# A change to a kernel

A Trainium2 kernel in raw Bass for eight cores. Each change is traced through the code before it is run; then its result is given, and at the end why.

## The inputs

From the reference program:

~~~python
D_MODEL = 1024
BATCH = 4
SEQ = 8192
DEPTH = 2
A_WIDTH = D_MODEL // 2
CONV_WIDTH = 3
B_WIDTH = D_MODEL // 2
POOL_WINDOWS = (2, 4, 8, 16)
B_GROUPS = len(POOL_WINDOWS)
B_GROUP_DIM = B_WIDTH // B_GROUPS
EVEN_IN = 4 * A_WIDTH + 2 * B_WIDTH
EVEN_MIX = A_WIDTH + B_WIDTH
C_WIDTH = D_MODEL
C_HEADS = 8
C_HEAD_DIM = C_WIDTH // C_HEADS
CHUNK = 128
ODD_IN = 3 * C_WIDTH
N_EVEN = (DEPTH + 1) // 2
N_ODD = DEPTH // 2
EPS = 1e-6
def setup_inputs(seed: int = 0) -> dict:
    key = jax.random.key(seed)
    ks = jax.random.split(key, 16)
    f32 = jnp.float32
    nrm = lambda k, shape, s: jax.random.normal(k, shape, f32) * s
    return {
        "x": nrm(ks[0], (BATCH, SEQ, D_MODEL), 1.0),
        "pre_norm": 1.0 + nrm(ks[1], (DEPTH, D_MODEL), 0.05),
        "post_norm": 1.0 + nrm(ks[2], (DEPTH, D_MODEL), 0.05),
        "even_w_in": nrm(ks[3], (N_EVEN, D_MODEL, EVEN_IN), D_MODEL ** -0.5),
        "even_conv_w": nrm(ks[4], (N_EVEN, CONV_WIDTH, A_WIDTH), CONV_WIDTH ** -0.5),
        "even_pool_w": nrm(ks[5], (N_EVEN, B_GROUPS, B_GROUP_DIM, B_GROUP_DIM), B_GROUP_DIM ** -0.5),
        "even_pool_scale": 1.0 + nrm(ks[6], (N_EVEN, B_WIDTH), 0.1),
        "even_w_out": nrm(ks[7], (N_EVEN, EVEN_MIX, D_MODEL), EVEN_MIX ** -0.5),
        "odd_w_in": nrm(ks[8], (N_ODD, D_MODEL, ODD_IN), D_MODEL ** -0.5),
        "odd_ln_g": 1.0 + nrm(ks[9], (N_ODD, C_WIDTH), 0.05),
        "odd_ln_b": nrm(ks[10], (N_ODD, C_WIDTH), 0.02),
        "odd_w_s": nrm(ks[11], (N_ODD, C_HEADS, CHUNK, CHUNK), CHUNK ** -0.5),
        "odd_b_s": 1.0 + nrm(ks[12], (N_ODD, C_HEADS, CHUNK), 0.1),
        "odd_w_out": nrm(ks[13], (N_ODD, C_WIDTH, D_MODEL), C_WIDTH ** -0.5),
    }
~~~

## The kernel

This version passes the check below. Parts that the changes do not touch are left out, as marked.

~~~python
import numpy as np
import concourse.bass as bass
import concourse.mybir as mybir
from concourse.bass_utils import run_bass_kernel_spmd
from contextlib import ExitStack
F32 = mybir.dt.float32
BF16 = mybir.dt.bfloat16
AF = mybir.ActivationFunctionType
ALU = mybir.AluOpType
NCORES = 8
D = 1024
T = 512
NT = 8
NB = 2 * NT
HAL = 16
EPS = 1e-6
RD = 1.0 / 32
NA = 112
NA2 = 256
RING = 6
NPE = 2
def layer_of(k):
    return 0 if k < NT else 1
def _order():
    st = [("ldp", 0, 0), ("ldp", 0, 1), ("ldp", 0, 2), ("ldp", 0, 3), ("ldp", -1, 0),
# ... lines 26 to 30 left out
    for k in range(NB):
        p, n = k - 1, k + 1
        last = n == NB
        def nxt(*kinds):
            return [] if last else [(kind, n, i) for kind, i in kinds]
        def prv(*kinds):
            return [] if p < 0 else [(kind, p, i) for kind, i in kinds]
        head = []
        if k >= 2:
            head += [("st", k - 2, 3)]
        head += nxt(("ldp", 2), ("ldp", 3))
        mid1 = prv(("st", 0), ("ldr", 2))
        mid2 = prv(("st", 1), ("ldr", 3))
        mid2 += [("ldr", k, 0), ("ldr", k, 1)]
        if k + 2 < NB:
            mid2 += [("ldp", k + 2, 0), ("ldp", k + 2, 1)]
        mid3 = prv(("st", 2))
        if k == 1:
            head = [("ldr", 0, 0), ("ldr", 0, 1), ("ldp", 2, 0), ("ldp", 2, 1), ("ldp", 2, 2), ("ldp", 2, 3)]
        def out(u):
            return prv(("out", u), ("pvar", u))
        if k == 0:
# ... lines 53 to 58 left out
            st += [("A", 0, 3), ("sq", 1, 2), ("var", 1, 2), ("A", -1, 3), ("tr", 1, 0), ("tr", 1, 1), ("B", -1, 2)]
            st += [("sq", 1, 3), ("var", 1, 3), ("pre", 1, 2), ("fold", 0, 3), ("pre", 1, 3), ("conv", 0, 3), ("B", 0, 2), ("tr", 1, 2)]
            st += [("tr", 1, 3), ("late", 0, 2), ("B", -1, 3), ("B", 0, 3)]
        elif k == 1:
            st += head
            st += [("A", k, 0), ("B", k, 0), ("out", p, 0), ("pvar", p, 0), ("conv", k, 0), ("pst", p, 0)] + mid1
            st += [("A", k, 1)] + nxt(("sq", 0), ("sq", 1)) + [("conv", k, 1), ("out", p, 1), ("pvar", p, 1)]
            st += [("pst", p, 1)] + mid2 + [("B", k, 1)] + nxt(("ssum", 0), ("var", 0), ("sq", 2))
            st += [("A", k, 2)] + nxt(("sq", 3), ("pre", 0), ("pre", 1)) + [("out", p, 2), ("pvar", p, 2), ("conv", k, 2)]
            st += [("pst", p, 2)] + mid3 + nxt(("tr", 0)) + [("B", k, 2)] + nxt(("ssum", 1), ("var", 1), ("tr", 1))
            st += [("A", k, 3)] + nxt(("pre", 2), ("pre", 3), ("tr", 2), ("tr", 3), ("gm", 0))
            st += [("out", p, 3), ("pvar", p, 3), ("conv", k, 3), ("pst", p, 3), ("B", k, 3)]
        elif layer_of(k) == 0:
            st += head
            st += [("A", k, 0)] + nxt(("sq", 0), ("sq", 1))
            st += [("B", k, 0)] + prv(("out", 0)) + nxt(("ssum", 0), ("var", 0)) + prv(("pvar", 0)) + [("conv", k, 0)]
            st += prv(("pst", 0)) + mid1
            st += [("A", k, 1)] + nxt(("pre", 0), ("pre", 1)) + [("conv", k, 1)]
            st += prv(("out", 1), ("pvar", 1)) + nxt(("sq", 2)) + prv(("pst", 1)) + mid2
            if k == 2:
                st += [("mask", 2, 0)]
            if k == NT - 1:
                st += [("wuz", k, h) for h in range(3)]
            st += [("B", k, 1)] + nxt(("sq", 3), ("tr", 0))
            st += [("A", k, 2)] + nxt(("ssum", 1), ("var", 1), ("tr", 1))
            st += prv(("out", 2), ("pvar", 2)) + [("conv", k, 2)] + [("setup1", 2, 0), ("setup2", 2, 0)] * (k == 2)
            st += prv(("pst", 2)) + mid3 + nxt(("pre", 2), ("pre", 3)) + [("B", k, 2)]
            if k == NT - 1:
                st += [("wuz", k, h) for h in range(3, 6)]
            st += [("A", k, 3)] + nxt(("tr", 2), ("tr", 3), ("gm", 0))
            st += prv(("out", 3), ("pvar", 3)) + [("conv", k, 3)] + prv(("pst", 3)) + [("B", k, 3)]
            if k == 2:
                st += [("wv", 2, 0)]
            if k == NT - 1:
                st += [("wuz", k, 6), ("wuz", k, 7)]
        elif k == NT:
            st += head
            st += [("V", k, 0), ("vn", k, 0), ("V", k, 1), ("vn", k, 1), ("V", k, 2), ("vn", k, 2)]
            st += [("out", p, 0), ("pvar", p, 0), ("pst", p, 0)] + mid1
            st += [("V", k, 3), ("vn", k, 3)] + nxt(("sq", 0)) + [("H", k, 0), ("out", p, 1), ("pvar", p, 1)] + nxt(("sq", 1))
            st += [("S", k, 0), ("yh", k, 0), ("pst", p, 1)] + mid2 + [("wout1", k, 0)]
            st += [("S", k, 1), ("H", k, 1), ("yh", k, 1), ("wout1", k, 1)] + nxt(("sq", 2))
            st += [("S", k, 2), ("H", k, 2), ("yh", k, 2), ("wout1", k, 2)] + nxt(("ssum", 0), ("var", 0), ("sq", 3))
            st += [("out", p, 2), ("pvar", p, 2)] + nxt(("pre", 0), ("pre", 1)) + [("pst", p, 2)] + mid3 + [("wout1", k, 3)]
            st += [("S", k, 3), ("H", k, 3), ("yh", k, 3)] + nxt(("tr", 0), ("ssum", 1), ("var", 1))
            st += [("S", k, 4), ("H", k, 4), ("yh", k, 4)] + nxt(("tr", 1), ("pre", 2), ("pre", 3))
            st += [("S", k, 5), ("H", k, 5), ("yh", k, 5)] + nxt(("tr", 2))
            st += [("out", p, 3), ("pvar", p, 3)] + nxt(("tr", 3), ("gm", 0)) + [("pst", p, 3)]
            st += [("S", k, 6), ("H", k, 6), ("yh", k, 6)]
            st += [("S", k, 7), ("H", k, 7), ("yh", k, 7)]
        else:
            st += head
            st += [("V", k, 0), ("vn", k, 0)] + nxt(("sq", 0))
            st += [("V", k, 1), ("vn", k, 1)] + nxt(("sq", 1))
            st += [("out", p, 0), ("pvar", p, 0), ("pst", p, 0)] + mid1 + [("V", k, 2), ("vn", k, 2)]
            st += [("V", k, 3), ("vn", k, 3)] + nxt(("ssum", 0), ("var", 0)) + [("out", p, 1), ("pvar", p, 1)]
            st += [("H", k, 0), ("pst", p, 1)] + mid2 + [("S", k, 0), ("yh", k, 0)] + nxt(("pre", 0))
            st += [("S", k, 1), ("H", k, 1), ("yh", k, 1)] + nxt(("pre", 1))
            st += [("S", k, 2), ("H", k, 2), ("yh", k, 2)] + nxt(("tr", 0), ("sq", 2))
            st += [("out", p, 2), ("pvar", p, 2)] + nxt(("tr", 1), ("sq", 3)) + [("pst", p, 2)] + mid3
            st += [("ldr", k, 2), ("ldr", k, 3)] * last
            st += [("S", k, 3), ("H", k, 3), ("yh", k, 3)] + nxt(("ssum", 1), ("var", 1))
            st += [("S", k, 4), ("H", k, 4), ("yh", k, 4)] + nxt(("pre", 2))
            st += [("S", k, 5), ("H", k, 5), ("yh", k, 5)] + nxt(("pre", 3), ("tr", 2))
            st += ([("out", p, 3), ("pvar", p, 3)] + nxt(("tr", 3), ("gm", 0)) + [("pst", p, 3)]) * (not last)
            st += [("S", k, 6), ("H", k, 6), ("yh", k, 6)]
            st += [("S", k, 7), ("H", k, 7), ("yh", k, 7)]
    k = NB - 1
# ... lines 127 to 130 left out
ORDER = _order()
def _numbered(kinds):
    return {s: n + 1 for n, s in enumerate(s for s in ORDER if s[0] in kinds)}
def build_nc():
    TOK = NT * T
# ... lines 136 to 145 left out
    win0_d = dt("win0", [20, 128, 8, 128], F32, kind="ExternalInput").ap()
    wxp_d = dt("wxp", [4, 128, D], F32, kind="ExternalInput").ap()
    winv_d = dt("winv", [D, D], F32, kind="ExternalInput").ap()
    winz_d = dt("winz", [16, 128, 8, 128], F32, kind="ExternalInput").ap()
    wout_d = [dt(f"wout{l}", [D, D], F32, kind="ExternalInput").ap() for l in range(2)]
    x1_d = dt("x1", [TOK, D], F32, kind="Internal").ap()
    out_d = dt("out", [TOK, D], F32, kind="ExternalOutput").ap()
    es = ExitStack()
    with es:
        def sb(name, shape, dtype):
            return es.enter_context(nc.sbuf_tensor(name, shape, dtype))
        def ps(name, shape, dtype):
            return es.enter_context(nc.psum_tensor(name, shape, dtype))
        def sem(name):
            return es.enter_context(nc.semaphore(name))
# ... lines 161 to 178 left out
        edge = sb("edge", [128, 4 * HAL], F32)
        vbuf = sb("vbuf", [128, 4, D], BF16)
        tmpo = [sb(f"tmpo{i}", [128, D], F32) for i in range(2)]
        gpo = sb("gpo_sb", [128, 2, D], F32)
        cst = sb("cstA", [128, NA], F32)
        cst2 = sb("cst2_sb", [128, NA2], F32)
        onesf = sb("onesf", [128, 128], F32)
        cterm = sb("cterm", [128, 8, 128], F32)
        wsT = sb("wsT_bf", [128, 8, 128], BF16)
        plw = sb("plw_bf", [128, 4, 128], BF16)
        identb = sb("identb", [128, 128], BF16)
        small = sb("small", [128, 354], F32)
        psG = [ps(f"psG{i}", [128, 2 * 512], F32) for i in range(3)]
        psO = ps("psO", [128, D], F32)
        s_cst, s_blk, s_wst, s_bsb, s_plw = [
            sem(n) for n in ("cst_in", "blk_in", "wst_in", "bsb_in", "plw_in")]
        s_gpo = [sem(f"gpo{l}_in") for l in range(2)]
        s_ld = [sem(f"ring_in{i}") for i in range(RING)]
        s_st = [sem(f"stored{i}") for i in range(RING)]
        s_w0 = [sem(f"w0_{i}_in") for i in range(12)]
        s_wo0 = [sem(f"wout0_{q}_in") for q in range(4)]
        s_wo1 = sem("wout1_in")
        s_wv = sem("wv_in")
        s_wxp = [sem(f"wxp{j}_in") for j in range(4)]
        s_wz = [sem(f"wz{h}_in") for h in range(8)]
        g_eps, s_half, s_warm, s_ones, s_zero, s_rcnt, s_ident, s_masked, s_rows, s_cterm = [
            sem(n) for n in ("pool_eps", "half_done", "warm_done", "ones_done", "zeroed", "rcnt_done", "ident_done", "masked", "rowsums", "cterm_done")]
        p_tr, p_ch, p_ss, p_fold, p_v, p_sv, p_out = [
            sem(n) for n in ("pe_tr", "pe_chunk", "pe_ss", "pe_fold", "pe_v", "pe_sv", "pe_out")]
        a_table, a_sq, a_xs, a_fold, a_xa, a_za, a_xp, a_zp, a_vn, a_zh, a_po = [
            sem(n) for n in ("act_table", "act_sq", "act_xs", "act_fold", "act_xa", "act_za", "act_xp", "act_zp", "act_vn", "act_zh", "act_po")]
        d_var, d_xs, d_hT, d_halo, d_h, d_g, d_c1, d_c2, d_xh, d_sum, d_pool, d_edge, d_yb, d_bn, d_agg, \
            d_lnv, d_nm, d_sv, d_uz, d_pv, d_to, d_pg, d_tr, d_gm = [
                sem(n) for n in ("dve_var", "dve_xs", "dve_hT", "dve_halo", "dve_h", "dve_g", "dve_c1", "dve_c2",
                                 "dve_xh", "dve_sum", "dve_pool", "dve_edge", "dve_yb", "dve_bn", "dve_agg",
# ... lines 214 to 217 left out
        cwc = lambda j, i: cst[:, 16 + j * 3 + i:17 + j * 3 + i]
        pscl = lambda j: cst[:, 28 + j:29 + j]
        lngc = lambda h: cst[:, 32 + h:33 + h]
        lnbc = lambda h: cst[:, 40 + h:41 + h]
        neghalf = lambda n: small[:, 346:346 + n]
        rcnt = lambda g: small[:, 282 + g * 16:298 + g * 16]
        maskv = cst2[:, 0:128]
        blk = cst2[:, 128:256]
        wxp = Wv[:, 4:8, :]
        wm = Wv[:, 0:2, :].rearrange("p k n -> p (k n)").bitcast(F32)
        par = lambda k: max(k, 0) % 2
        col = lambda k, a, b: small[:, par(k) * 140 + a:par(k) * 140 + b]
        c_ss = lambda k, a, b: col(k, a, b)
        c_var = lambda k, a, b: col(k, 16 + a, 16 + b)
# ... lines 232 to 236 left out
        nSq, nVar, nPre, nTr, nA, nB, nV, nH, nS, nOut, nSt = [
            _numbered((kind,)) for kind in ("sq", "var", "pre", "tr", "A", "B", "V", "H", "S", "out", "st")]
        realA = {s: n + 1 for n, s in enumerate(s for s in ORDER if s[0] == "A" and s[1] >= 0)}
        realB = {s: n + 1 for n, s in enumerate(s for s in ORDER if s[0] == "B" and s[1] >= 0)}
        nXs = nSq
        nSum1 = {s: n + 1 for n, s in enumerate(s for s in ORDER if s[0] == "var" and s[1] >= NPE)}
        vcols = lambda k, j: (0, 1) if k < 0 else (j, j + 1) if k < NPE else (8 * j, 8 * j + 8)
        var_of = lambda k, u: ("var", k, u if k < NPE else u // 2)
        nHT = {s: n + (n >= nTr["tr", 0, 3]) for s, n in nTr.items()}
        parts = {"A": ("xa", "gc", "za", "gb"), "B": ("xp", "zp"), "fold": ("f0", "f1"), "V": ("v0", "v1"), "H": ("z", "u"),
                 "S": ("s",), "tr": ("t",), "ssum": ("q",), "setup1": ("r0", "r1")}
        units, nCh = [], {}
        for s in ORDER:
            for part in () if s[0] == "tr" and s[1] >= NPE else (("ha",) if s[0] == "A" and s[1] < 0 else ("xp",) if s[0] == "B" and s[1] < 0
                         else parts.get(s[0], ())):
                units.append((s, part))
                if s[0] in ("A", "B", "H"):
# ... lines 254 to 256 left out
        def bank(s, part):
            n = number[s, part] % 6
            return psG[n // 2][:, (n % 2) * 512:(n % 2 + 1) * 512]
# ... lines 260 to 271 left out
        def pso(k, u):
            return psO[:, :] if k < NB - 1 or u == 3 else psG[u][:, :]
        @block.sync
        def _(e):
            def ring_free(s):
                n = use[s] - RING
                if n < 0:
                    return
                kind, k, u = uses[n]
                if kind == "ldp":
                    e.wait_ge(a_xs, nPre["pre", k, u])
                    if k < 1:
                        e.wait_ge(d_xs, nPre["pre", k, u])
                else:
                    e.wait_ge(*stored["st", k, u])
            for s in ORDER:
                kind, k, u = s
                if kind in ("ldp", "ldr"):
# ... lines 290 to 308 left out
                    if s == ("ldp", 1, 3):
                        e.dma_start(out=cst2[:, :], in_=cst2_d[:, :]).then_inc(s_blk, 16)
                        e.wait_ge(s_wo0[1], 16)
                        e.dma_start(out=gpo[:, 0, :], in_=gpo_d[:, 0:D]).then_inc(s_gpo[0], 16)
                    if s == ("ldp", 3, 3):
                        e.dma_start(out=gpo[:, 1, :], in_=gpo_d[:, D:2 * D]).then_inc(s_gpo[1], 16)
                    if s == ("ldp", 2, 3):
                        e.dma_start(out=wm, in_=wst_d[:, :]).then_inc(s_wst, 16)
                        e.dma_start(out=cterm[:, :, :], in_=bsb_d.rearrange("p (h t) -> p h t", h=8)).then_inc(s_bsb, 16)
                elif kind == "st":
                    ti = k % NT
                    dst = (x1_d if layer_of(k) == 0 else out_d)[ti * T + u * 128:ti * T + u * 128 + 128, :]
                    if k < NB - 1:
                        e.wait_ge(g_add, nOut["out", k, u])
                    elif u == 3:
                        for eh in range(2):
# ... lines 325 to 334 left out
        def _(e):
            def bank_free(s, part):
                n = number[s, part] - 6
                if n >= 0:
                    released(*units[n])
            def released(q, part):
# ... lines 341 to 362 left out
                elif part == "u":
                    e.wait_ge(d_uz, nH[q])
                elif part == "s":
                    e.wait_ge(d_sv, nS[q])
                elif part == "t":
                    e.wait_ge(d_hT, nHT[q])
                elif part == "q":
                    e.wait_ge(d_var, nSum1["var", q[1], q[2]])
                elif part == "r0":
                    e.wait_ge(s_cterm, 4)
                elif part == "r1":
                    e.wait_ge(s_cterm, 8)
            def chunk(slot, dst, rhs, ready=None):
                for dk in range(8):
                    if ready is not None:
                        rows_ready(ready, dk)
                    i = e.matmul(out=dst, lhsT=Win[:, slot, dk, :], rhs=rhs[:, dk, :], start=(dk == 0), stop=(dk == 7))
                return i
            def first_half(pair):
                e.wait_ge(d_hT, nHT["tr", 0, 1])
                e.wait_ge(s_w0[pair], 16)
                for i in (2 * pair, 2 * pair + 1):
                    part = parts["A"][i]
                    bank_free(("A", 0, 0), part)
                    chunk(i, bank(("A", 0, 0), part)[:, 0:256], hT[0][:, :, 0:256])
            def rows_ready(k, dk):
                if k >= NPE:
                    e.wait_ge(d_gm, 8 * (k - NPE) + dk + 1)
                elif dk == 0:
                    e.wait_ge(d_hT, nHT["tr", k, 3] - (k == 0))
                elif dk == 4 and k == 0:
                    e.wait_ge(d_hT, nHT["tr", 0, 3])
            def warm(n):
                for _ in range(n):
                    e.matmul(out=psO[:, 0:512], lhsT=vbuf[:, 0, 0:128], rhs=vbuf[:, 0, 0:512], start=True, stop=True)
            e.wait_ge(s_warm, 1)
            for s in ORDER:
                kind, k, j = s
                if kind == "tr" and k < NPE:
# ... lines 402 to 409 left out
                    dst = bank(s, "t").bitcast(BF16)
                    e.wait_ge(a_xs, nPre["pre", k, j])
                    if k < 1:
                        e.wait_ge(d_xs, nPre["pre", k, j])
                    bank_free(s, "t")
                    for dk in range(8):
                        i = e.transpose(out=dst[:, dk * 128:dk * 128 + rows], in_=xi[0:rows, dk * 128:(dk + 1) * 128],
                                        identity=identb[0:rows, 0:rows])
                    i.then_inc(p_tr, 1)
                    if k == 0 and j == 3:
                        warm(4)
                        first_half(1)
                elif kind in ("A", "B") and k < 0:
                    e.wait_ge(d_hT, nHT["tr", -1, 0])
                    if kind == "A":
                        bank_free(s, "ha")
                        e.wait_ge(s_w0[3 * j], 16)
                        chunk(6 * j, bank(s, "ha")[:, 0:HAL], hTh)
                        chunk(6 * j + 1, bank(s, "ha")[:, HAL:2 * HAL], hTh).then_inc(p_ch, 1)
                    else:
                        bank_free(s, "xp")
                        e.wait_ge(a_fold, 2 * j + 2)
                        chunk(6 * j + 4, bank(s, "xp")[:, 0:HAL], hTh).then_inc(p_ch, 1)
                elif kind in ("A", "B"):
                    if s == ("A", 0, 0):
                        for i, part in enumerate(parts["A"]):
                            chunk(i, bank(s, part)[:, 256:512], hT[0][:, :, 256:512],
                                  0 if i == 0 else None).then_inc(p_ch, 1)
                        continue
                    for i, part in enumerate(parts[kind]):
                        if k == 0 and i % 2 == 0:
                            e.wait_ge(s_w0[3 * j + (2 if kind == "B" else i // 2)], 16)
                        bank_free(s, part)
                        chunk(6 * j + (4 if kind == "B" else 0) + i, bank(s, part), hT[par(k)],
                              k if s == ("A", k, 0) and i == 0 else None).then_inc(p_ch, 1)
                elif kind == "ssum":
                    if k == NPE and j == 0:
                        e.wait_ge(s_blk, 16)
                    e.wait_ge(a_sq, nSq["sq", k, 2 * j + 1])
                    bank_free(s, "q")
                    e.matmul(out=bank(s, "q")[:, 0:8], lhsT=blk, rhs=c_ss(k, 8 * j, 8 * j + 8), start=True,
                             stop=True).then_inc(p_ss, 1)
                elif kind == "fold":
                    e.wait_ge(s_plw, 16)
                    e.wait_ge(s_wxp[j], 16)
                    for dk in range(8):
                        part = f"f{dk // 4}"
                        if dk % 4 == 0:
# ... lines 458 to 460 left out
                        if dk % 4 == 3:
                            i.then_inc(p_fold, 1)
                elif kind == "V":
                    if nV[s] == 1:
                        e.wait_ge(s_wv, 64)
                    for eh in range(2):
                        part = f"v{eh}"
                        bank_free(s, part)
                        for dk in range(8):
                            if j == 0 and eh == 0:
                                rows_ready(k, dk)
                            i = e.matmul(out=bank(s, part), lhsT=hT[par(k)][:, dk, j * 128:(j + 1) * 128],
                                         rhs=Wv[:, dk, eh * 512:(eh + 1) * 512], start=(dk == 0), stop=(dk == 7))
                        i.then_inc(p_v, 1)
                elif kind == "H":
                    if k == NT:
                        e.wait_ge(s_wz[j], 16)
                    for i, part in enumerate(("z", "u")):
                        bank_free(s, part)
                        chunk(2 * j + i, bank(s, part), hT[par(k)]).then_inc(p_ch, 1)
                elif kind == "S":
                    bank_free(s, "s")
                    e.wait_ge(a_vn, 2 * nV["V", k, 3])
                    for tt in range(4):
                        i = e.matmul(out=bank(s, "s")[:, tt * 128:(tt + 1) * 128],
                                     lhsT=vbuf[:, tt, j * 128:(j + 1) * 128], rhs=wsT[:, j, :], start=True, stop=True)
                    i.then_inc(p_sv, 1)
                elif kind == "setup1":
                    e.wait_ge(s_ones, 1)
                    e.wait_ge(s_masked, 1)
                    for half in range(2):
                        bank_free(s, f"r{half}")
                        e.matmul(out=bank(s, f"r{half}"), lhsT=onesf[:, :], rhs=wm[:, half * 512:(half + 1) * 512],
                                 start=True, stop=True).then_inc(s_rows, 1)
                elif kind == "out":
                    l = layer_of(k)
# ... lines 497 to 499 left out
                    elif nOut[s] > 1:
                        e.wait_ge(d_to, nOut["out", NB - 2, 3] if k == NB - 1 else nOut[s] - 1)
                    if l == 0:
                        e.wait_ge(g_ya, realA["A", k, 3])
# ... lines 504 to 519 left out
        def _(e):
            e.wait_ge(s_zero, 1)
            e.activation(out=small[:, 281:282], in_=small[:, 280:281], func=AF.Square).then_inc(a_table, 1)
            for s in ORDER:
# ... lines 524 to 580 left out
                elif kind == "B":
                    e.wait_ge(p_ch, nCh[s, "xp"])
                    if k > 0:
                        e.wait_ge(d_xh, realB["B", k - 1, j])
                    e.activation(out=xpbuf[j][:, HAL:HAL + T], in_=bank(s, "xp"), func=AF.Copy).then_inc(a_xp, 1)
                    e.wait_ge(p_ch, nCh[s, "zp"])
                    if realB[s] > 2:
                        e.wait_ge(d_yb, realB[s] - 2)
                    e.activation(out=tmpz[realB[s] % 2][:, :], in_=bank(s, "zp"), func=AF.Silu).then_inc(a_zp, 1)
                elif kind == "vn":
                    e.wait_ge(d_nm, nV["V", k, j])
                    if k > NT:
                        e.wait_ge(p_sv, nS["S", k - 1, 7])
                    for eh in range(2):
                        e.activation(out=vbuf[:, j, eh * 512:(eh + 1) * 512], in_=bank(("V", k, j), f"v{eh}"),
                                     func=AF.Identity, bias=c_ln(k, j, 16, 17),
                                     scale=c_ln(k, j, 15, 16)).then_inc(a_vn, 1)
                elif kind == "H":
                    e.wait_ge(p_ch, nCh[s, "z"])
                    if nH[s] > 2:
                        e.wait_ge(g_yh, nH[s] - 2)
# ... lines 602 to 604 left out
                elif kind == "out":
                    e.wait_ge(p_out, nOut[s])
                    if k == NB - 1 and j == 3:
                        for eh in range(2):
                            e.wait_ge(p_out, nOut[s] + eh)
                            e.activation(out=vbuf[:, j, eh * 512:(eh + 1) * 512],
                                         in_=pso(k, j)[:, eh * 512:(eh + 1) * 512], func=AF.Square,
# ... lines 612 to 622 left out
        def _(e):
            nSum = 0
            for s in ORDER:
                kind, k, j = s
                l = layer_of(k)
                if s == ("B", 0, 2):
                    continue
                if kind == "late":
                    kind, s = "B", ("B", k, j)
                if kind == "var" and k >= NPE:
                    lo, hi = vcols(k, j)
                    e.wait_ge(p_ss, 2 * (k - NPE) + j + 1)
                    e.tensor_scalar(out=c_var(k, lo, hi), in0=bank(("ssum", k, j), "q")[:, 0:8], scalar1=EPS,
                                    scalar2=None, op0=ALU.add).then_inc(d_var, 1)
                elif kind == "pre" and k < 1:
                    rows = HAL if k < 0 else 128
                    xi = xs[(nXs["sq", k, j] - 1) % 4]
                    e.wait_ge(g_r, nVar[var_of(k, j)])
                    e.tensor_scalar(out=xi.rearrange("p (c a i) -> p a c i", c=8, a=4)[0:rows, 2:4],
                                    in0=row("ldp", k, j).rearrange("p (a c i) -> p a c i", a=4, c=8)[0:rows, 2:4],
                                    scalar1=c_r(k, j, j + 1)[0:rows, :], scalar2=None, op0=ALU.mult).then_inc(d_xs, 1)
                    if s == ("pre", 0, 3):
                        e.wait_ge(s_zero, 1)
                        e.reciprocal(out=small[:, 282:346], in_=cst[:, 48:112]).then_inc(s_rcnt, 1)
                elif kind == "tr" and k >= NPE:
                    e.wait_ge(a_xs, nPre["pre", k, j])
                    if k >= 2 and j == 0:
                        e.wait_ge(p_ch, last_chunk[k - 2])
                    e.transpose(out=hT[par(k)][:, :, j * 128:(j + 1) * 128],
                                in_=xs[(nXs["sq", k, j] - 1) % 4].rearrange("p (c t) -> p c t", c=8)).then_inc(d_tr, 1)
                elif kind == "gm":
                    e.wait_ge(d_tr, 4 * (k - NPE + 1))
                    for c in range(8):
                        e.tensor_scalar(out=hT[par(k)][:, c, :], in0=hT[par(k)][:, c, :],
                                        scalar1=cst[:, l * 8 + c:l * 8 + c + 1], scalar2=None,
                                        op0=ALU.mult).then_inc(d_gm, 1)
                elif kind == "tr":
                    rows = HAL if k < 0 else 128
                    dst = hTh[:, :, :] if k < 0 else hT[par(k)][:, :, j * 128:j * 128 + rows]
                    e.wait_ge(p_tr, nTr[s])
                    if s == ("tr", 0, 0):
                        e.wait_ge(s_cst, 16)
# ... lines 665 to 679 left out
                elif kind == "A":
                    b = realA[s] % 2
                    e.wait_ge(a_xa, nA[s])
                    e.wait_ge(p_ch, nCh[s, "gc"])
                    if k > 0:
                        e.wait_ge(g_c0, realA["A", k - 1, j])
# ... lines 686 to 809 left out
                elif kind == "pvar":
                    n = nOut["out", k, j]
                    e.wait_ge(a_po, n)
                    e.tensor_scalar(out=c_pv(k, j), in0=c_pss(k, j), scalar1=EPS, scalar2=None,
                                    op0=ALU.add).then_inc(d_pv, 1)
                elif kind == "pg":
                    n = nOut["out", k, j]
# ... lines 817 to 823 left out
                elif kind == "pst" and k == NB - 1:
# ... lines 825 to 829 left out
                    e.scalar_tensor_tensor(out=x_in[:, :], in0=tmpo[n % 2][:, :], scalar=c_pr(k, j), in1=x_in[:, :],
                                           op0=ALU.mult, op1=ALU.add).then_inc(d_to, 1)
                elif kind == "pst":
                    n = nOut["out", k, j]
# ... lines 834 to 839 left out
        def _(e):
            e.memset(ap=small[:, 0:282], constant=0.0).then_inc(s_zero, 1)
            e.memset(ap=neghalf(8), constant=-0.5).then_inc(s_half, 1)
            e.memset(ap=vbuf[:, 0, 0:512], constant=0.0).then_inc(s_warm, 1)
            e.wait_ge(s_warm, 1)
            e.affine_select(out=identb[:, :], in_=vbuf[:, 0, 0:128], pattern=[[-1, 128]], base=0, channel_multiplier=1,
                            compare_op=ALU.not_equal, fill=1.0).then_inc(s_ident, 1)
            e.wait_ge(s_half, 1)
            for s in ORDER:
# ... lines 849 to 858 left out
                elif kind == "plw":
                    e.dma_start(out=plw[:, :, :], in_=plw_d[:, :, :]).then_inc(s_plw, 16)
                    e.memset(ap=onesf[:, :], constant=1.0).then_inc(s_ones, 1)
                elif kind == "var":
                    lo, hi = vcols(k, j)
                    if k < NPE:
                        e.wait_ge(a_sq, nSq["sq", k, hi - 1])
                        e.tensor_scalar(out=c_var(k, lo, hi), in0=c_ss(k, lo, hi), scalar1=EPS, scalar2=0.0,
                                        op0=ALU.add, op1=ALU.add).then_inc(g_eps, 1)
                        e.wait_ge(g_eps, nVar[s])
                    else:
                        e.wait_ge(d_var, nSum1["var", k, j])
                    e.tensor_tensor(out=c_r(k, lo, hi), in0=c_var(k, lo, hi), in1=neghalf(hi - lo),
                                    op=ALU.pow).then_inc(g_r, 1)
                elif kind == "A" and k >= 0:
                    b = realA[s] % 2
                    e.wait_ge(d_h, nA[s] if k > 0 else max(nA[s], nA["A", -1, j]))
                    if realA[s] > 2:
                        e.wait_ge(g_ya, realA[s] - 2)
                    e.tensor_scalar(out=tmpc[b][:, :], in0=hbuf[j][:, 0:T], scalar1=cwc(j, 0), scalar2=0.0,
                                    op0=ALU.mult, op1=ALU.add).then_inc(g_c0, 1)
                elif kind == "conv":
                    n = realA["A", k, j]
                    e.wait_ge(d_c2, n)
                    e.wait_ge(d_g, n)
                    if k >= 2:
                        e.wait_ge(p_out, nOut["out", k - 2, 3])
                    e.tensor_tensor(out=yT[par(k)][:, j, :], in0=tmpc[n % 2][:, :], in1=tmps[n % 2][:, :],
                                    op=ALU.mult).then_inc(g_ya, 1)
# ... lines 888 to 890 left out
                elif kind == "yh":
                    n = nH["H", k, j]
                    e.wait_ge(d_sv, n)
                    e.wait_ge(d_uz, n)
                    e.wait_ge(p_out, nOut["out", k - 2, 3])
                    e.tensor_tensor(out=yT[par(k)][:, j, :], in0=tmpv[n % 2][:, :], in1=tmph[n % 2][:, :],
                                    op=ALU.mult).then_inc(g_yh, 1)
# ... lines 898 to 901 left out
                elif kind == "pst" and k < NB - 1:
# ... lines 903 to 905 left out
                    e.wait_ge(d_to, n)
                    e.tensor_tensor(out=x_in[:, :], in0=x_in[:, :], in1=tmpo[n % 2][:, :], op=ALU.add).then_inc(g_add, 1)
                elif kind == "wout0":
                    e.dma_start(out=Wout0[:, 2 * j:2 * j + 2, :],
                                in_=wout_d[0][j * 256:(j + 1) * 256, :].rearrange(
                                    "(k p) n -> p k n", p=128)).then_inc(s_wo0[j], 16)
                elif kind == "wv":
                    e.wait_ge(s_masked, 2)
                    e.wait_ge(s_rows, 2)
                    e.wait_ge(p_fold, 8)
                    for q in range(4):
                        e.dma_start(out=Wv[:, 2 * q:2 * q + 2, :],
                                    in_=winv_d[q * 256:(q + 1) * 256, :].rearrange(
                                        "(k p) n -> p k n", p=128)).then_inc(s_wv, 16)
                elif kind == "wuz":
                    q = ("A", k, j // 3) if j % 3 < 2 else ("B", k, j // 3)
                    e.wait_ge(p_ch, nCh[q, parts[q[0]][(2 * j + 1) % 6 % 4]])
                    e.dma_start(out=Win[:, 2 * j:2 * j + 2, :, :], in_=winz_d[2 * j:2 * j + 2, :, :, :].rearrange(
                        "s p k n -> p s k n")).then_inc(s_wz[j], 16)
                elif kind == "wout1":
                    e.wait_ge(p_ch, nCh[("B", NT - 1, 3), "zp"])
                    e.dma_start(out=Wout[1][:, 2 * j:2 * j + 2, :],
                                in_=wout_d[1][j * 256:(j + 1) * 256, :].rearrange(
# ... lines 929 to 941 left out
        c[:, 48 + g * 16:48 + (g + 1) * 16] = cnt.astype(np.float32)[None, :]
    return c
def _host_consts2():
    c = np.zeros((128, NA2), np.float32)
    s = np.arange(128)
    c[:, 0:128] = (s[:, None] <= s[None, :]).astype(np.float32)
    c[:, 128:256] = (s[:, None] % 32 == s[None, :] % 32).astype(np.float32)
    return c
def _chunks(w, order):
    c = w.reshape(8, 128, w.shape[1] // 128, 128).transpose(2, 1, 0, 3)
    return np.ascontiguousarray(c[order])
PLACES = np.arange(D).reshape(4, 8, 32).transpose(1, 0, 2).reshape(D)
_NC_CACHE = {}
def kernel(**inputs):
# ... lines 956 to 960 left out
    TOK = NT * T
# ... lines 962 to 972 left out
        lo = c * TOK
# ... lines 974 to 991 left out
~~~

## The check

Each version is built for the chip and then run in the instruction-level simulator with its race detector on. The run must end, and the outputs must be finite and agree with the reference within bounds. A version can fail by a data race, a semaphore race, a deadlock, NaN or inf, wrong values, a read of memory that it has not written, or a refusal by the build. The simulator fills memory that was never written with NaN and refuses most reads of bytes that still belong to an earlier tile. The race detector takes semaphore waits and drains, with what follows from them, as order. Queue order serves between TensorE's matmuls and transposes, except in the row-tile case below; on another engine it does not order a compute instruction's write after an earlier compute instruction's read, whatever the distance. It also counts as data races, when nothing orders them, two engines on one PSUM bank and 32-partition quadrant, reads included; two matmuls from different row tiles of one tiling mode into one bank and quadrant; and two Pool instructions in which different Q7 cores both read or both write the same 16 partitions, the cores being counted from each operand's start partition. A wait on an engine's compute instruction covers its earlier compute instructions. Most reads of SBUF or PSUM bytes last written under another tensor's name are refused, padding included.

## Change 1, to the kernel above

~~~diff
--- before.py
+++ after.py
@@ -16,7 +16,7 @@
 EPS = 1e-6
 RD = 1.0 / 32
 NA = 112
-NA2 = 256
+NA2 = 128
 RING = 6
 NPE = 2
 def layer_of(k):
@@ -62,16 +62,16 @@
         elif k == 1:
             st += head
             st += [("A", k, 0), ("B", k, 0), ("out", p, 0), ("pvar", p, 0), ("conv", k, 0), ("pst", p, 0)] + mid1
-            st += [("A", k, 1)] + nxt(("sq", 0), ("sq", 1)) + [("conv", k, 1), ("out", p, 1), ("pvar", p, 1)]
-            st += [("pst", p, 1)] + mid2 + [("B", k, 1)] + nxt(("ssum", 0), ("var", 0), ("sq", 2))
-            st += [("A", k, 2)] + nxt(("sq", 3), ("pre", 0), ("pre", 1)) + [("out", p, 2), ("pvar", p, 2), ("conv", k, 2)]
-            st += [("pst", p, 2)] + mid3 + nxt(("tr", 0)) + [("B", k, 2)] + nxt(("ssum", 1), ("var", 1), ("tr", 1))
+            st += [("A", k, 1)] + nxt(("sq", 0), ("sq", 1), ("ss", 0)) + [("conv", k, 1), ("out", p, 1), ("pvar", p, 1)]
+            st += [("pst", p, 1)] + mid2 + [("B", k, 1)] + nxt(("var", 0), ("sq", 2))
+            st += [("A", k, 2)] + nxt(("sq", 3), ("ss", 1), ("pre", 0), ("pre", 1)) + [("out", p, 2), ("pvar", p, 2), ("conv", k, 2)]
+            st += [("pst", p, 2)] + mid3 + nxt(("tr", 0)) + [("B", k, 2)] + nxt(("var", 1), ("tr", 1))
             st += [("A", k, 3)] + nxt(("pre", 2), ("pre", 3), ("tr", 2), ("tr", 3), ("gm", 0))
             st += [("out", p, 3), ("pvar", p, 3), ("conv", k, 3), ("pst", p, 3), ("B", k, 3)]
         elif layer_of(k) == 0:
             st += head
-            st += [("A", k, 0)] + nxt(("sq", 0), ("sq", 1))
-            st += [("B", k, 0)] + prv(("out", 0)) + nxt(("ssum", 0), ("var", 0)) + prv(("pvar", 0)) + [("conv", k, 0)]
+            st += [("A", k, 0)] + nxt(("sq", 0), ("sq", 1), ("ss", 0))
+            st += [("B", k, 0)] + prv(("out", 0)) + nxt(("var", 0)) + prv(("pvar", 0)) + [("conv", k, 0)]
             st += prv(("pst", 0)) + mid1
             st += [("A", k, 1)] + nxt(("pre", 0), ("pre", 1)) + [("conv", k, 1)]
             st += prv(("out", 1), ("pvar", 1)) + nxt(("sq", 2)) + prv(("pst", 1)) + mid2
@@ -79,8 +79,8 @@
                 st += [("mask", 2, 0)]
             if k == NT - 1:
                 st += [("wuz", k, h) for h in range(3)]
-            st += [("B", k, 1)] + nxt(("sq", 3), ("tr", 0))
-            st += [("A", k, 2)] + nxt(("ssum", 1), ("var", 1), ("tr", 1))
+            st += [("B", k, 1)] + nxt(("sq", 3), ("ss", 1), ("tr", 0))
+            st += [("A", k, 2)] + nxt(("var", 1), ("tr", 1))
             st += prv(("out", 2), ("pvar", 2)) + [("conv", k, 2)] + [("setup1", 2, 0), ("setup2", 2, 0)] * (k == 2)
             st += prv(("pst", 2)) + mid3 + nxt(("pre", 2), ("pre", 3)) + [("B", k, 2)]
             if k == NT - 1:
@@ -95,12 +95,12 @@
             st += head
             st += [("V", k, 0), ("vn", k, 0), ("V", k, 1), ("vn", k, 1), ("V", k, 2), ("vn", k, 2)]
             st += [("out", p, 0), ("pvar", p, 0), ("pst", p, 0)] + mid1
-            st += [("V", k, 3), ("vn", k, 3)] + nxt(("sq", 0)) + [("H", k, 0), ("out", p, 1), ("pvar", p, 1)] + nxt(("sq", 1))
+            st += [("V", k, 3), ("vn", k, 3)] + nxt(("sq", 0)) + [("H", k, 0), ("out", p, 1), ("pvar", p, 1)] + nxt(("sq", 1), ("ss", 0))
             st += [("S", k, 0), ("yh", k, 0), ("pst", p, 1)] + mid2 + [("wout1", k, 0)]
             st += [("S", k, 1), ("H", k, 1), ("yh", k, 1), ("wout1", k, 1)] + nxt(("sq", 2))
-            st += [("S", k, 2), ("H", k, 2), ("yh", k, 2), ("wout1", k, 2)] + nxt(("ssum", 0), ("var", 0), ("sq", 3))
+            st += [("S", k, 2), ("H", k, 2), ("yh", k, 2), ("wout1", k, 2)] + nxt(("var", 0), ("sq", 3), ("ss", 1))
             st += [("out", p, 2), ("pvar", p, 2)] + nxt(("pre", 0), ("pre", 1)) + [("pst", p, 2)] + mid3 + [("wout1", k, 3)]
-            st += [("S", k, 3), ("H", k, 3), ("yh", k, 3)] + nxt(("tr", 0), ("ssum", 1), ("var", 1))
+            st += [("S", k, 3), ("H", k, 3), ("yh", k, 3)] + nxt(("tr", 0), ("var", 1))
             st += [("S", k, 4), ("H", k, 4), ("yh", k, 4)] + nxt(("tr", 1), ("pre", 2), ("pre", 3))
             st += [("S", k, 5), ("H", k, 5), ("yh", k, 5)] + nxt(("tr", 2))
             st += [("out", p, 3), ("pvar", p, 3)] + nxt(("tr", 3), ("gm", 0)) + [("pst", p, 3)]
@@ -109,15 +109,15 @@
         else:
             st += head
             st += [("V", k, 0), ("vn", k, 0)] + nxt(("sq", 0))
-            st += [("V", k, 1), ("vn", k, 1)] + nxt(("sq", 1))
+            st += [("V", k, 1), ("vn", k, 1)] + nxt(("sq", 1), ("ss", 0))
             st += [("out", p, 0), ("pvar", p, 0), ("pst", p, 0)] + mid1 + [("V", k, 2), ("vn", k, 2)]
-            st += [("V", k, 3), ("vn", k, 3)] + nxt(("ssum", 0), ("var", 0)) + [("out", p, 1), ("pvar", p, 1)]
+            st += [("V", k, 3), ("vn", k, 3)] + nxt(("var", 0)) + [("out", p, 1), ("pvar", p, 1)]
             st += [("H", k, 0), ("pst", p, 1)] + mid2 + [("S", k, 0), ("yh", k, 0)] + nxt(("pre", 0))
-            st += [("S", k, 1), ("H", k, 1), ("yh", k, 1)] + nxt(("pre", 1))
-            st += [("S", k, 2), ("H", k, 2), ("yh", k, 2)] + nxt(("tr", 0), ("sq", 2))
-            st += [("out", p, 2), ("pvar", p, 2)] + nxt(("tr", 1), ("sq", 3)) + [("pst", p, 2)] + mid3
+            st += [("S", k, 1), ("H", k, 1), ("yh", k, 1)] + nxt(("pre", 1), ("sq", 2))
+            st += [("S", k, 2), ("H", k, 2), ("yh", k, 2)] + nxt(("tr", 0), ("sq", 3), ("ss", 1))
+            st += [("out", p, 2), ("pvar", p, 2)] + nxt(("tr", 1)) + [("pst", p, 2)] + mid3
             st += [("ldr", k, 2), ("ldr", k, 3)] * last
-            st += [("S", k, 3), ("H", k, 3), ("yh", k, 3)] + nxt(("ssum", 1), ("var", 1))
+            st += [("S", k, 3), ("H", k, 3), ("yh", k, 3)] + nxt(("var", 1))
             st += [("S", k, 4), ("H", k, 4), ("yh", k, 4)] + nxt(("pre", 2))
             st += [("S", k, 5), ("H", k, 5), ("yh", k, 5)] + nxt(("pre", 3), ("tr", 2))
             st += ([("out", p, 3), ("pvar", p, 3)] + nxt(("tr", 3), ("gm", 0)) + [("pst", p, 3)]) * (not last)
@@ -149,6 +149,7 @@
     winz_d = dt("winz", [16, 128, 8, 128], F32, kind="ExternalInput").ap()
     wout_d = [dt(f"wout{l}", [D, D], F32, kind="ExternalInput").ap() for l in range(2)]
     x1_d = dt("x1", [TOK, D], F32, kind="Internal").ap()
+    ss_d = dt("ss", [2 * (NB - NPE), 128, 8], F32, kind="Internal").ap()
     out_d = dt("out", [TOK, D], F32, kind="ExternalOutput").ap()
     es = ExitStack()
     with es:
@@ -182,6 +183,7 @@
         gpo = sb("gpo_sb", [128, 2, D], F32)
         cst = sb("cstA", [128, NA], F32)
         cst2 = sb("cst2_sb", [128, NA2], F32)
+        gat = sb("gat", [128, 2, 4, 8], F32)
         onesf = sb("onesf", [128, 128], F32)
         cterm = sb("cterm", [128, 8, 128], F32)
         wsT = sb("wsT_bf", [128, 8, 128], BF16)
@@ -192,6 +194,8 @@
         psO = ps("psO", [128, D], F32)
         s_cst, s_blk, s_wst, s_bsb, s_plw = [
             sem(n) for n in ("cst_in", "blk_in", "wst_in", "bsb_in", "plw_in")]
+        s_ss = sem("ss_out")
+        s_gat = [sem(f"gat{i}_in") for i in range(2)]
         s_gpo = [sem(f"gpo{l}_in") for l in range(2)]
         s_ld = [sem(f"ring_in{i}") for i in range(RING)]
         s_st = [sem(f"stored{i}") for i in range(RING)]
@@ -203,8 +207,8 @@
         s_wz = [sem(f"wz{h}_in") for h in range(8)]
         g_eps, s_half, s_warm, s_ones, s_zero, s_rcnt, s_ident, s_masked, s_rows, s_cterm = [
             sem(n) for n in ("pool_eps", "half_done", "warm_done", "ones_done", "zeroed", "rcnt_done", "ident_done", "masked", "rowsums", "cterm_done")]
-        p_tr, p_ch, p_ss, p_fold, p_v, p_sv, p_out = [
-            sem(n) for n in ("pe_tr", "pe_chunk", "pe_ss", "pe_fold", "pe_v", "pe_sv", "pe_out")]
+        p_tr, p_ch, p_fold, p_v, p_sv, p_out = [
+            sem(n) for n in ("pe_tr", "pe_chunk", "pe_fold", "pe_v", "pe_sv", "pe_out")]
         a_table, a_sq, a_xs, a_fold, a_xa, a_za, a_xp, a_zp, a_vn, a_zh, a_po = [
             sem(n) for n in ("act_table", "act_sq", "act_xs", "act_fold", "act_xa", "act_za", "act_xp", "act_zp", "act_vn", "act_zh", "act_po")]
         d_var, d_xs, d_hT, d_halo, d_h, d_g, d_c1, d_c2, d_xh, d_sum, d_pool, d_edge, d_yb, d_bn, d_agg, \
@@ -221,8 +225,7 @@
         lnbc = lambda h: cst[:, 40 + h:41 + h]
         neghalf = lambda n: small[:, 346:346 + n]
         rcnt = lambda g: small[:, 282 + g * 16:298 + g * 16]
-        maskv = cst2[:, 0:128]
-        blk = cst2[:, 128:256]
+        maskv = cst2[:, :]
         wxp = Wv[:, 4:8, :]
         wm = Wv[:, 0:2, :].rearrange("p k n -> p (k n)").bitcast(F32)
         par = lambda k: max(k, 0) % 2
@@ -244,7 +247,7 @@
         var_of = lambda k, u: ("var", k, u if k < NPE else u // 2)
         nHT = {s: n + (n >= nTr["tr", 0, 3]) for s, n in nTr.items()}
         parts = {"A": ("xa", "gc", "za", "gb"), "B": ("xp", "zp"), "fold": ("f0", "f1"), "V": ("v0", "v1"), "H": ("z", "u"),
-                 "S": ("s",), "tr": ("t",), "ssum": ("q",), "setup1": ("r0", "r1")}
+                 "S": ("s",), "tr": ("t",), "setup1": ("r0", "r1")}
         units, nCh = [], {}
         for s in ORDER:
             for part in () if s[0] == "tr" and s[1] >= NPE else (("ha",) if s[0] == "A" and s[1] < 0 else ("xp",) if s[0] == "B" and s[1] < 0
@@ -315,6 +318,16 @@
                     if s == ("ldp", 2, 3):
                         e.dma_start(out=wm, in_=wst_d[:, :]).then_inc(s_wst, 16)
                         e.dma_start(out=cterm[:, :, :], in_=bsb_d.rearrange("p (h t) -> p h t", h=8)).then_inc(s_bsb, 16)
+                elif kind == "ss":
+                    n = 2 * (k - NPE) + u
+                    e.wait_ge(a_sq, nSq["sq", k, 2 * u + 1])
+                    e.dma_start(out=ss_d[n, :, :], in_=c_ss(k, 8 * u, 8 * u + 8)).then_inc(s_ss, 16)
+                    e.wait_ge(s_ss, 16 * (n + 1))
+                    if n > 1:
+                        e.wait_ge(d_var, n - 1)
+                    for b in range(4):
+                        e.dma_start(out=gat[32 * b:32 * b + 32, n % 2, :, :], in_=ss_d[n, :, :].rearrange(
+                            "(a i) c -> i a c", a=4)).then_inc(s_gat[n % 2], 16)
                 elif kind == "st":
                     ti = k % NT
                     dst = (x1_d if layer_of(k) == 0 else out_d)[ti * T + u * 128:ti * T + u * 128 + 128, :]
@@ -366,8 +379,6 @@
                     e.wait_ge(d_sv, nS[q])
                 elif part == "t":
                     e.wait_ge(d_hT, nHT[q])
-                elif part == "q":
-                    e.wait_ge(d_var, nSum1["var", q[1], q[2]])
                 elif part == "r0":
                     e.wait_ge(s_cterm, 4)
                 elif part == "r1":
@@ -442,13 +453,6 @@
                         bank_free(s, part)
                         chunk(6 * j + (4 if kind == "B" else 0) + i, bank(s, part), hT[par(k)],
                               k if s == ("A", k, 0) and i == 0 else None).then_inc(p_ch, 1)
-                elif kind == "ssum":
-                    if k == NPE and j == 0:
-                        e.wait_ge(s_blk, 16)
-                    e.wait_ge(a_sq, nSq["sq", k, 2 * j + 1])
-                    bank_free(s, "q")
-                    e.matmul(out=bank(s, "q")[:, 0:8], lhsT=blk, rhs=c_ss(k, 8 * j, 8 * j + 8), start=True,
-                             stop=True).then_inc(p_ss, 1)
                 elif kind == "fold":
                     e.wait_ge(s_plw, 16)
                     e.wait_ge(s_wxp[j], 16)
@@ -631,9 +635,10 @@
                     kind, s = "B", ("B", k, j)
                 if kind == "var" and k >= NPE:
                     lo, hi = vcols(k, j)
-                    e.wait_ge(p_ss, 2 * (k - NPE) + j + 1)
-                    e.tensor_scalar(out=c_var(k, lo, hi), in0=bank(("ssum", k, j), "q")[:, 0:8], scalar1=EPS,
-                                    scalar2=None, op0=ALU.add).then_inc(d_var, 1)
+                    n = 2 * (k - NPE) + j
+                    e.wait_ge(s_gat[n % 2], 64 * (n // 2 + 1))
+                    e.tensor_reduce(out=c_var(k, lo, hi), in_=gat[:, n % 2, :, :].rearrange("p a c -> p c a"),
+                                    axis=mybir.AxisListType.X, op=ALU.add).then_inc(d_var, 1)
                 elif kind == "pre" and k < 1:
                     rows = HAL if k < 0 else 128
                     xi = xs[(nXs["sq", k, j] - 1) % 4]
@@ -865,9 +870,11 @@
                         e.wait_ge(a_sq, nSq["sq", k, hi - 1])
                         e.tensor_scalar(out=c_var(k, lo, hi), in0=c_ss(k, lo, hi), scalar1=EPS, scalar2=0.0,
                                         op0=ALU.add, op1=ALU.add).then_inc(g_eps, 1)
-                        e.wait_ge(g_eps, nVar[s])
                     else:
                         e.wait_ge(d_var, nSum1["var", k, j])
+                        e.tensor_scalar(out=c_var(k, lo, hi), in0=c_var(k, lo, hi), scalar1=EPS, scalar2=0.0,
+                                        op0=ALU.add, op1=ALU.add).then_inc(g_eps, 1)
+                    e.wait_ge(g_eps, nVar[s])
                     e.tensor_tensor(out=c_r(k, lo, hi), in0=c_var(k, lo, hi), in1=neghalf(hi - lo),
                                     op=ALU.pow).then_inc(g_r, 1)
                 elif kind == "A" and k >= 0:
@@ -945,7 +952,6 @@
     c = np.zeros((128, NA2), np.float32)
     s = np.arange(128)
     c[:, 0:128] = (s[:, None] <= s[None, :]).astype(np.float32)
-    c[:, 128:256] = (s[:, None] % 32 == s[None, :] % 32).astype(np.float32)
     return c
 def _chunks(w, order):
     c = w.reshape(8, 128, w.shape[1] // 128, 128).transpose(2, 1, 0, 3)
~~~

### Trace

1. Hunks in the diff's order:
   - `NA2` goes from 256 to 128, so `cst2` halves.
   - The `k == 1`, layer-0, `k == NT` and last branches of `_order` drop `("ssum", n, i)` and add `("ss", n, i)` after the second `sq` of each pair. The last branch also moves `sq` 2 and 3 earlier.
   - New DRAM tensor `ss_d` [28, 128, 8].
   - New SBUF tile `gat` [128, 2, 4, 8].
   - New semaphores `s_ss` and `s_gat[0..1]`; `p_ss` goes.
   - `maskv` becomes all of `cst2`, and `blk` goes.
   - `parts` loses `"ssum"`, so PSUM unit numbers shift.
   - The sync queue gains an `ss` branch of one store and four gather loads.
   - `released` loses `"q"`, and TensorE loses the `ssum` matmul.
   - VectorE `var` becomes a `tensor_reduce` of `gat`.
   - Pool `var` adds EPS for `k >= NPE` too, with the `g_eps` wait shared.
   - The host constant `blk` goes.

2. `cst2`: the tile is [128, 128] and the load is `cst2[:, :]` from `cst2_d[:, :]`. `_host_consts2` fills `c[:, 0:128]` of [128, 128]. The declaration of `cst2_d` is left out. `s_blk` still counts that load. The removed `e.wait_ge(s_blk, 16)` protected `blk`, which no longer exists; whether the reader of `maskv` waits on `s_blk` itself is in omitted lines. This stays open and is not charged.

3. Shapes and indices: `n = 2 * (k - NPE) + u` runs from 0 (k=2, u=0) to 27 (k=15, u=1), and `ss_d` has 28 rows. `ss_d[n]` is [128, 8]; `"(a i) c -> i a c"` with a=4 gives [32, 4, 8], matching `gat[32b:32b+32, n%2, :, :]`. The SBUF side takes its partitions from dim 0 only, which is what the Trainium skill asks of SBUF operands. Partition 32b+i receives the four partial sums of rows i, 32+i, 64+i and 96+i, the same set that `blk` selected through `s % 32`. The reduce reads `p c a`, [128, 8, 4], over X and writes [128, 8], all fp32. The values agree with the old sum.

4. Semaphores: can different increments meet one wait? `s_ss` has one DMA in flight, because the queue waits for `16 * (n + 1)` before going on. `s_gat[n % 2]` takes 4 × 16 = 64 per use. For n=2 the queue first waits `d_var >= 1`, which the n=0 reduce raises after its own wait for 64. So the 64 of n=2 cannot mix with n=0, and `gat` slot 0 is not overwritten before it is read. For n=27 the wait is `d_var >= 26`, the reduce of n=25, the same slot. This closes.

5. DRAM read after write: the Trainium skill says two DMAs on the same queue are not ordered and only the full completion count is. `e.wait_ge(s_ss, 16 * (n + 1))` stands between the store and the four gathers, so the order holds.

6. Pool arithmetic: `g_eps` now rises once per `var` for every k, so `nVar[s]` matches the count. The in-place EPS add follows `d_var`, and `pow` follows `g_eps`. `c_var` of k+2 is written only after `a_sq` of k+2. Those squares come later on ScalarE than `pre` of k, which needs `g_r` (the `pre` code for k ≥ 2 is partly left out). This closes on the printed lines.

7. Does the sync queue, which now carries `ss`, block on something that needs a later `ss`? Its other waits are in `ring_free`: a load that is use number m waits until use m − 6 is free. For an earlier `ldp` this is `e.wait_ge(a_xs, nPre["pre", k, u])`, that is, until that row's `pre` has run.

8. Block k=1 by hand, loads only, in ORDER. `head` holds ldr(0,0), ldr(0,1), ldp(2,0), ldp(2,1), ldp(2,2), ldp(2,3), numbered r to r+5. `mid1` adds ldr(0,2), r+6. `mid2` adds ldr(0,3) r+7, ldr(1,0) r+8, ldr(1,1) r+9, ldp(3,0) r+10 and ldp(3,1) r+11.
   - r+6 waits for st(0,0), issued just before it.
   - r+7 waits for st(0,1), also just before it.
   - r+8 reuses r+2, ldp(2,0), so it waits for pre(2,0).
   - r+9 waits for pre(2,1).
   - r+10 reuses r+4, ldp(2,2), so ldp(3,0) waits for pre(2,2).
   - r+11 waits for pre(2,3).

9. What does pre(2,0) need? By `var_of`, row u=0 needs var(2,0), which needs `s_gat[0] >= 64`, which comes from ss(2,0). That `ss` stands after sq(2,1) in the line with `("A", k, 1)`, before `mid2`. Sync has therefore issued it, and r+8 and r+9 can pass, provided ScalarE reaches pre(2,0). ScalarE reaches it after sq(2,2) and sq(2,3), whose loads were issued in `head`.

10. What does pre(2,2) need? `var_of(2, 2)` gives ("var", 2, 1). Its scale comes from the Pool `pow`, which waits `d_var >= nSum1["var", 2, 1]`, which is 2. That increment is the second reduce, behind `e.wait_ge(s_gat[n % 2], 64 * (n // 2 + 1))` with n=1, so `s_gat[1] >= 64`. Only ss(2,1) raises `s_gat[1]`. ss(2,1) is in the line starting `("A", k, 2)`, after `mid2`, on the same sync queue.

11. The cycle: sync stands at ldp(3,0) waiting for `a_xs` to reach pre(2,2). pre(2,2) waits for `g_r` of var(2,1), which waits for `d_var`, which waits for `s_gat[1]`. `s_gat[1]` is raised by DMAs that sync would issue after ldp(3,0). Could `a_xs` reach the count otherwise? It counts `pre` in order on ScalarE, so pre(2,2) or later must run, and none can. Formerly `ssum` sat on TensorE, so sync could wait here safely.

12. Is the numbering firm? The definitions of `use` and `uses`, and the call of `ring_free` in the load branch, are left out. Yet `n = use[s] - RING` with `RING = 6` and six slots in `s_ld` show one count over the loads in ORDER. The layer-0 branch repeats the pattern: ldp(k+2,0) in `mid2` is six loads after ldp(n,2) in `head`, while `("ss", 1)` follows `B(k, 1)`, after `mid2`.

13. Other places: the order of `sq` among themselves is unchanged in the last branch. sq(n,2) takes the `xs` slot of sq(n-1,2), whose `tr` was in the previous block, so moving it ahead of tr(n,0) does not reuse a live slot. PSUM banks renumber through `units` alone, and `bank_free` follows that list.

14. Weighing: data layout, semaphore counts and ordering of the new DMAs close. The cycle of step 11 does not depend on timing and is met in block k=1, before any new result reaches an output. The forecast is a deadlock with sync at ldp(3,0), VectorE at var(2,1) on `s_gat[1]`, and Pool and ScalarE behind it.

Verdict before the run: it deadlocks (chance of passing: 4 in 100).

### Result

The version deadlocked.

~~~text
DeadlockException: Deadlock detected!
simulate(): machine quiescent with 5 timeline(s) still parked — deadlock:
  Core 0: SP waits for ACT, ACT waits for PL, PL waits for DVE, DVE waits for SP.
  Core 0: SP is stuck at I-114 (EventSemaphore, just before kernel.py:307): act_xs (Sem170) is 11 and must be >= 12. ACT I-6613 (Activation, kernel.py:552) would add 1, but comes 4 instructions after I-6609, where ACT is stuck; 53 more instructions would add to it.
  Core 0: ACT is stuck at I-6609 (EventSemaphore, just before kernel.py:552): pool_r (Sem203) is 10 and must be >= 11. PL I-10399 (TensorTensor, kernel.py:878) would add 1, but comes 3 instructions after I-10396, where PL is stuck; 26 more instructions would add to it.
  Core 0: PL is stuck at I-10396 (EventSemaphore, just before kernel.py:875): dve_var (Sem179) is 1 and must be >= 2. DVE I-8253 (TensorReduce, kernel.py:640) would add 1, but comes 1 instruction after I-8252, where DVE is stuck; 26 more instructions would add to it.
  Core 0: DVE is stuck at I-8252 (EventSemaphore, just before kernel.py:640): gat1_in (Sem107) is 0 and must be >= 64. SP I-127 (DMACopy, kernel.py:329) would add 16, but comes 13 instructions after I-114, where SP is stuck; 55 more instructions would add to it.
  Core 0: PE is stuck at I-1758 (EventSemaphore, just before kernel.py:390): dve_gm (Sem202) is 0 and must be >= 1. DVE I-8270 (TensorScalarPtr, kernel.py:661) would add 1, but comes 18 instructions after I-8252, where DVE is stuck; 111 more instructions would add to it.
~~~

## Trying a fix

Step 11 found it: SP I-114 is ldp(3,0)'s wait for act_xs 12, and I-127, 13 instructions later, is ss(2,1)'s first gather, which DVE I-8252 needs on gat1_in. The `ss` DMAs must leave the queue that runs ahead; ScalarE, which makes the squares, can issue them.

~~~diff
--- before.py
+++ after.py
@@ -319,14 +319,4 @@
                         e.dma_start(out=wm, in_=wst_d[:, :]).then_inc(s_wst, 16)
                         e.dma_start(out=cterm[:, :, :], in_=bsb_d.rearrange("p (h t) -> p h t", h=8)).then_inc(s_bsb, 16)
-                elif kind == "ss":
-                    n = 2 * (k - NPE) + u
-                    e.wait_ge(a_sq, nSq["sq", k, 2 * u + 1])
-                    e.dma_start(out=ss_d[n, :, :], in_=c_ss(k, 8 * u, 8 * u + 8)).then_inc(s_ss, 16)
-                    e.wait_ge(s_ss, 16 * (n + 1))
-                    if n > 1:
-                        e.wait_ge(d_var, n - 1)
-                    for b in range(4):
-                        e.dma_start(out=gat[32 * b:32 * b + 32, n % 2, :, :], in_=ss_d[n, :, :].rearrange(
-                            "(a i) c -> i a c", a=4)).then_inc(s_gat[n % 2], 16)
                 elif kind == "st":
                     ti = k % NT
@@ -592,4 +582,16 @@
                         e.wait_ge(d_yb, realB[s] - 2)
                     e.activation(out=tmpz[realB[s] % 2][:, :], in_=bank(s, "zp"), func=AF.Silu).then_inc(a_zp, 1)
+                elif kind == "ss":
+                    n = 2 * (k - NPE) + j
+                    if n == 0:
+                        e.wait_ge(s_blk, 16)
+                    e.wait_ge(a_sq, nSq["sq", k, 2 * j + 1])
+                    e.dma_start(out=ss_d[n, :, :], in_=c_ss(k, 8 * j, 8 * j + 8)).then_inc(s_ss, 16)
+                    e.wait_ge(s_ss, 16 * (n + 1))
+                    if n > 1:
+                        e.wait_ge(d_var, n - 1)
+                    for b in range(4):
+                        e.dma_start(out=gat[32 * b:32 * b + 32, n % 2, :, :], in_=ss_d[n, :, :].rearrange(
+                            "(a i) c -> i a c", a=4)).then_inc(s_gat[n % 2], 16)
                 elif kind == "vn":
                     e.wait_ge(d_nm, nV["V", k, j])
~~~

On ScalarE each `ss` waits only for its own squares, its own store and a reduce two `ss` back, and the first also for `s_blk`, all earlier in ORDER, so SP may again wait for pre(2,2). Counts stay as they were. The restored `s_blk` wait keeps the old order between the `cst2` load and any reader of `maskv`. The risk is a left-out reader that relied on the order through the removed `p_ss`; it weighs moderately. Chance of passing: 80 in 100.

The patched version passed the check.

The run confirms that `ss` on ScalarE breaks the cycle; on a chip it was not run. The patch cures the fault and keeps the DMA sum, but ScalarE now waits for each store's completion and the earlier reduce. The `s_blk` wait is meant to guard a left-out reader of `maskv`; that such a reader needs it is a guess. Moving the early `ldp` pair of `mid2` behind `("ss", 1)` in every branch is another place to mend.

## Why change 1 failed

A queue executes its list in order, so an instruction may not wait for work that needs a later one on the same queue; the order of the list in `_order` decides it. Before the change TensorE made the sum, and its `ssum` needed no later sync instruction. A chip would hang too, since the waits are unsatisfiable on any schedule, and the Trainium skill's hang guide lists that as a cause.

The trace in hindsight. The forecast was right, and steps 8 to 11 decided it.

Step 7 is false: "Its other waits are in `ring_free`". The `st` branch also waits, with `e.wait_ge(g_add, nOut["out", k, u])`, and `("ldp", 1, 3)` waits on `s_wo0[1]`. The cycle does not use them. Step 10's "Only ss(2,1) raises `s_gat[1]`" is too strong: every `ss` with u = 1 raises it, but all the others come later on the same queue, so the cycle holds.

Step 12 rested on the left-out `use` and `uses`; the wait for 12 confirms the distance of six in block 1. Step 11's `g_r` wait of `pre`, also left out, is confirmed by ACT waiting on `pool_r`. Step 2's doubt about `s_blk` stays open: the patched version adds a wait on it, so its pass does not show whether the reader of `maskv` waits by itself.

To carry over. When work moves to another queue, check that no instruction ahead of it on that queue waits, directly or through other engines, for its result. Here the waiting instruction was a ring load ahead of the `ss` DMAs.
